# A change to a kernel

A Trainium2 kernel in raw Bass. Each change is traced through the code before it is run; then its result is given, and at the end why.

## The inputs

From the reference program:

~~~python
D_MODEL = 1024
BATCH = 1
SEQ = 256
DEPTH = 2
N_MIXERS = 4
N_HEADS = 8
HEAD_DIM = D_MODEL // N_HEADS
ROPE_THETA = 10000.0
Q_BLOCK = 128
HG_CHUNK = 64
DA_HALF = HEAD_DIM // 2
NSA_GROUPS = 2
NSA_HPG = N_HEADS // NSA_GROUPS
CMP_BLOCK = 32
CMP_STRIDE = 16
SLC_BLOCK = 64
SLC_TOPK = 16
WINDOW = 512
NSA_Q_BLOCK = 64
D_FF = 2816
N_EXPERTS = 8
TOP_K = 2
D_FF_EXPERT = 3584
MOE_BLOCK = 128
LN_EPS = 1e-5
NEG = -1e30
FORCE = 1e9
DEEPNORM_ALPHA = (2 * DEPTH) ** 0.25
DEEPNORM_BETA = (8 * DEPTH) ** -0.25
N_A_LAYERS = DEPTH // 2
N_B_LAYERS = DEPTH - N_A_LAYERS
CONV_WIDTH = 31
N_HEADS_2 = 16
HEAD_DIM_2 = D_MODEL // N_HEADS_2
D_FF_2 = 4 * D_MODEL
D_PLE = 256
EPS = 1e-6
NEG_BIG = -1e30
_drawn_inputs = setup_inputs
def setup_inputs(seed=0):
    out = dict(first_inputs(seed))
    for name, value in second_inputs(seed + 1).items():
        if name != "x":
            out[name + "_2"] = value
    return out
def setup_inputs(seed=0):
    import zlib
    import numpy as np
    out = dict(_drawn_inputs(seed))
    spreads = {}
    factors = {'hg_lb': 8.0,
     'hg_norm_g': 8.0,
     'da_norm_g': 8.0,
     'mix_norm_2': 3.388,
     'conv_b_pw1_2': 8.0,
     'conv_b_dw_2': 4.07,
     'conv_ln_g_2': 3.149,
     'conv_ln_b_2': 8.0,
     'conv_b_pw2_2': 2.697,
     'kv_norm_2': 6.17,
     'ple_norm_2': 8.0}
    for name, (base, spread) in spreads.items():
        noise = np.random.default_rng([zlib.crc32(name.encode()), seed]).standard_normal(out[name].shape)
        drawn = base * np.exp(spread * noise) if base else spread * noise
        out[name] = __import__('jax').numpy.asarray(drawn.astype(out[name].dtype))
    for name, factor in factors.items():
        out[name] = (out[name] * factor).astype(out[name].dtype)
    return out
~~~

## The kernel

This version passes the check below. Parts that the changes do not touch are left out, as marked.

~~~python
import math
from contextlib import ExitStack
import numpy as np
import concourse.bass as bass
from concourse import mybir
P = 128
D = 1024
SEQ = 256
NB = SEQ // P
KT = D // P
NH = 8
DEPTH = 2
# ... lines 13 to 18 left out
CONV = 31
# ... lines 20 to 26 left out
CH = KT * W
MAX_EXTRA = SEQ * 2 // (P + 1)
# ... lines 29 to 44 left out
def constant_table():
# ... lines 46 to 62 left out
    ang = (np.arange(SEQ, dtype=np.float32)[:, None] * inv[None, :]).astype(np.float32)
# ... lines 64 to 73 left out
class Plan:
    def __init__(self):
# ... lines 76 to 81 left out
        self.used = self.sums = 0
# ... lines 83 to 96 left out
    def use_project(self, chunks, g0):
        for i, c in enumerate(chunks):
            self.use(c, 0)
            self.use(c, 1, ("up", g0 + NB * (i + 1)))
    def use_mlp(self, chunks, down, g0):
        self.sums += NB
        for u in range(len(chunks) + 1):
# ... lines 104 to 106 left out
            if u >= 1:
                for x in down[u - 1]:
                    last = u == len(chunks) and x is down[u - 1][-1]
                    self.use(*x, ("acc", self.sums) if last else None)
    def use_out(self, c0):
        self.sums += NB
        for x in range(4):
            self.use(c0 + x // 2, x % 2, ("acc", self.sums) if x == 3 else None)
# ... lines 115 to 129 left out
def _program(nc, t, ctx):
    def sb(name, shape, dt=F32):
        return ctx.enter_context(nc.sbuf_tensor(name, shape, dt))
    def sem(name):
        return ctx.enter_context(nc.semaphore(name))
    acc = ctx.enter_context(nc.psum_tensor("acc", [P, 4, W], F32))
    up = ctx.enter_context(nc.psum_tensor("up", [P, 2, W], F32))
    tp = ctx.enter_context(nc.psum_tensor("tp", [P, 2, W], F32))
# ... lines 138 to 140 left out
    h = sb("h", [P, NB, D])
    xTh = sb("xTh", [P, KT, SEQ], F32R)
    xTl = sb("xTl", [P, KT, SEQ], F32R)
    big = sb("big", [P, H_END])
    rows = big[:, 0:2 * D]
# ... lines 146 to 152 left out
    arena = sb("arena", [P, 5, 2 * D])
    vecs = sb("vecs", [P, 10, KT])
    cols, rowcols = vecs[:, 0:7, :], vecs[:, 7:10, :]
    wdw = sb("wdw", [P, KT, CONV])
    wr = sb("wr", [P, KT, NE])
    wf = sb("wf", [P, KT, NH2])
    wrh, wrl = (sb(n, [P, KT, NE], F32R) for n in ("wrh", "wrl"))
    wfh, wfl = (sb(n, [P, KT, NH2], F32R) for n in ("wfh", "wfl"))
    bnd = sb("bnd", [P, 2, 6])
    mv = sb("mv", [P, NB, 2])
    sc = sb("sc", [P, NB, 8])
    ss = sb("ss", [P, NB, NH])
    rs = sb("rs", [P, NB, NH])
    lam = sb("lam", [P, 4 * 64 + 8])
    gn = sb("gn", [P, P])
    att = sb("att", [P, 2, 8])
    rt = sb("rt", [P, 16, NB, NE])
    ex = sb("ex", [P, 8, NE])
    slot = sb("slot", [P, NB, NE + MAX_EXTRA])
    gate = sb("gate", [P, NB, NE + MAX_EXTRA])
    extra = sb("extra", [P, 2 + MAX_EXTRA])
    extra_i = sb("extra_i", [P, 2 + MAX_EXTRA], I32)
    gs = sb("gs", [P, 1])
    fx = sb("fx", [P, 8, NB, NH2])
    ncT = sb("ncT", [P, SEQ])
    few = ncT
    bf = sb("bf", [P, NH2])
    ident = cst[:, C_ID:C_ID + P]
    aident = cst[:, C_AID:C_AID + P]
    ones = cst[:, C_ONES:C_ONES + P]
    tri = big[:, H_TRI:H_TRI + P]
    iota = cst[:, C_IOTA:C_IOTA + P]
    causal = cst[:, C_CAUS:C_CAUS + 2 * P]
    accb = acc[:, :, :].rearrange("p (b n) w -> p b (n w)", b=NB)
    lf, kT_, qT_, v_, o_ = (arena[:, i, :] for i in range(5))
    as_tm = lambda a: a.rearrange("p (b n) -> p b n", b=NB)
    as_cm = lambda a: a.rearrange("p (k n) -> p k n", k=KT)
    lf, v, o = as_tm(lf), as_tm(v_), as_tm(o_)
    qT, kT = as_cm(qT_), as_cm(kT_)
    flat = lambda a: a.rearrange("p a b -> p (a b)")
    hg_raw = flat(arena[:, 0:2, :])[:, 0:3 * D].rearrange("p (r n) -> p r n", r=3)
    lb, omlb = spare[:, 0:D], spare[:, D:2 * D]
    HG_SLOT = 7 % RING
    hgA, hgB = (ring[:, HG_SLOT, i * 2 * D:(i + 1) * 2 * D].rearrange("p (i s n) -> p i s n", i=2, s=8) for i in range(2))
    hgS = flat(half[:, :, :]).rearrange("p (s n) -> p s n", s=8)
    hgX = stage[:, 0, 0:P]
    hg_far = stage[:, 1, 0:2 * P].rearrange("p (i n) -> p i n", i=2)
    lev = hTh, hTl
    lfh, lfl = (a[:, :, :].rearrange("p k n -> p (k n)").rearrange("p (b n) -> p b n", b=NB) for a in (xTh, xTl))
    at_s = arena[:, 0, 0:D].rearrange("p (i c n) -> p i c n", i=2, c=2)
    at_p = arena[:, 0, D:2 * D].rearrange("p (i c n) -> p i c n", i=2, c=2)
    HALF_ROWS = [slice(0, 64), slice(64, P)]
    qz = [as_cm(a) for a in (qT_, spare)]
    onerow = lambda head: ident[:, head:head + 1].broadcast_to([P, P])
    xgh, xgl = xTh[:, :, 0:P], xTl[:, :, 0:P]
    y = as_tm(arena[:, 0, :])
    give_banks = [acc[:, 2, :], acc[:, 3, :], up[:, 0, :], up[:, 1, :]]
    yeh, yel = xTh[:, :, P:2 * P], xTl[:, :, P:2 * P]
    pick = arena[:, 2, 0:2 * P].rearrange("p (b n) -> p b n", b=NB)
    give = arena[:, 2, 2 * P:4 * P].rearrange("p (b n) -> p b n", b=NB)
    pickT = hTl[:, 1, 0:2 * P]
    PADC = CONV - 1
# ... lines 215 to 225 stand in the diff
    pe_Th, pe_Tl = (a[:, 0, :].rearrange("p (k n) -> p k n", k=2) for a in (hTh, hTl))
    def level_banks(n):
        return acc[:, 0:2, :] if n % 2 == 0 else tp[:, :, :]
    hg_cross = tp[:, 0, 0:P]
    def score_banks(n):
        return up if n % 2 == 0 else acc[:, 2:4, :]
    def ring_k(c, n=KT):
        return ring[:, c % RING, :].rearrange("p (k n) -> p k n", k=n)
    def ring_gu(c):
        return ring[:, c % RING, :].rearrange("p (k m n) -> p k m n", k=KT, m=2)
    pl = Plan()
    one = lambda n: [1] * n
    T_x = pl.take_turns(4)
    HG_CHUNKS = [0, 1, 4, 5, 2, 3, 6, 7]
    c_hg = pl.new_chunks(8, one(8))
    g_hg, t_hg = pl.take_steps([c < 4 for c in HG_CHUNKS for _ in range(NB)])
    pl.use_project([c_hg + i for i in range(8)], g_hg)
    T_hgo = pl.take_turns(4)
    c_hgo = pl.new_chunks(2, one(2))
    pl.use_out(c_hgo)
    T_ff = pl.take_turns(4)
    FF_UNITS = D_FF // HALF
    c_ff = pl.new_chunks(17, [1 if i % 3 == 2 or i == 16 else 2 for i in range(17)])
    ff_gu = [c_ff + 3 * (u // 2) + u % 2 for u in range(FF_UNITS)]
    ff_d = [c_ff + 3 * (u // 2) + (2 if u // 2 < FF_UNITS // 2 else 1) for u in range(FF_UNITS)]
    g_ff, t_ff = pl.take_steps([1] * (FF_UNITS * NB))
    pl.use_mlp(ff_gu, [[(ff_d[u], u % 2)] for u in range(FF_UNITS)], g_ff)
    T_da = pl.take_turns(4)
    c_da = pl.new_chunks(6, one(6))
    g_da, t_da = pl.take_steps([c < 4 for c in range(6) for _ in range(NB)])
    pl.use_project([c_da + i for i in range(6)], g_da)
    T_dao = pl.take_turns(4)
    c_dao = pl.new_chunks(2, one(2))
    pl.use_out(c_dao)
    T_moe = pl.take_turns(4)
    pl.chunk += -pl.chunk % RING
    EU = D_FFE // W
    before_moe = len(pl.halves)
    assert before_moe % SPLITS == 0
    c_after = pl.chunk
    FIRST, PASS = 4, 6 * EU
    LAST = NE - 1
    assert PASS % RAW == 0 and PASS % SPLITS == 0
    def counter(reg, first):
        def at(per, plus):
            n = first * per + plus
            return n if isinstance(reg, int) else reg * per + n
        return at
    half_no = lambda t, p: FIRST + 6 * (t - 1) + p if t else p
    def wait_count(eng, s, n):
        if not isinstance(n, int) or n > 0:
            eng.wait_ge(s, n)
    T_cv = pl.take_turns(4)
    c_pw1 = pl.new_chunks(4, [2] * 4)
    g_cv, t_cv = pl.take_steps([1] * 8)
    pl.use_project([c_pw1 + i for i in range(4)], g_cv)
    T_cback = pl.take_turns(4)
    T_cn = pl.take_turns(4)
    c_pw2 = pl.new_chunks(2, one(2))
    pl.use_out(c_pw2)
    after = []
# ... lines 287 to 294 left out
            d["T_q2"] = pl.take_turns(4)
            d["c_q"] = pl.new_chunks(2, one(2))
            d["g_q"], d["t_q"] = pl.take_steps([1] * 4)
            pl.use_project([d["c_q"] + c for c in range(2)], d["g_q"])
            d["T_o"] = pl.take_turns(4)
            d["c_o"] = pl.new_chunks(2, one(2))
            pl.use_out(d["c_o"])
        d["T_f"] = pl.take_turns(4)
        d["c_f"] = pl.new_chunks(16, one(16))
        d["g_ff"], d["t_ff"] = pl.take_steps([1] * 16)
        pl.use_mlp([d["c_f"] + 2 * u for u in range(8)],
                   [[(d["c_f"] + 2 * u + 1, x) for x in range(2)] for u in range(8)], d["g_ff"])
        d["T_p"] = pl.take_turns(1)
        d["T_g"] = pl.take_turns(4)
        d["c_p"] = pl.new_chunks(3, one(3))
        d["g_p"], _ = pl.take_steps([0] * 4)
        pl.use(d["c_p"], 0)
        pl.use_project([d["c_p"] + 1, d["c_p"] + 2], d["g_p"])
        after.append(d)
    w_ready = [sem(f"w_ready{s}") for s in range(RING)]
    s_hi = sem("s_hi")
    s_lo = sem("s_lo")
    s_used = sem("s_used")
    s_Th = sem("s_Th")
    s_cst = sem("s_cst")
    s_first = sem("s_first")
    s_big = sem("s_big")
    s_x = [sem(f"s_x{b}") for b in range(NB)]
    s_ident = sem("s_ident")
    s_small = sem("s_small")
    s_rowform = sem("s_rowform")
    s_turned_in = sem("s_turned_in")
    s_vecs = sem("s_vecs")
    s_gn = sem("s_gn")
    s_lb = sem("s_lb")
    s_rows = sem("s_rows")
    s_rows_free = sem("s_rows_free")
    s_pe = sem("s_pe")
    s_qz = sem("s_qz")
    s_ncz = sem("s_ncz")
    s_up = sem("s_up")
    s_act = sem("s_act")
    s_st = sem("s_st")
    s_T = sem("s_T")
    s_Te = sem("s_Te")
    s_acc = sem("s_acc")
    s_norm = sem("s_norm")
    s_nA = sem("s_nA")
    s_nD = sem("s_nD")
    d_ch = sem("d_ch")
    a_ch = sem("a_ch")
    s_lbA, s_lbD = sem("s_lbA"), sem("s_lbD")
    hg_m, hg_e, hg_ab, hg_s, hg_sm, hg_o, hg_sq, hg_og = (
        sem(n) for n in ("hg_decay", "hg_exp", "hg_scaled", "hg_scores", "hg_masked", "hg_out", "hg_square", "hg_gated"))
    at_S, at_sm, at_e, at_w, at_T, at_Te, at_O, at_sq, at_og = (
        sem(n) for n in ("at_scores", "at_masked", "at_exp", "at_weights", "at_turned", "at_copied", "at_out",
                         "at_square", "at_kept"))
    s_hn = sem("s_hn")
    s_rl, s_rp, s_ra, s_rd = sem("router_logits"), sem("router_places"), sem("router_act"), sem("router_done")
    moe = {n: sem(f"moe_{n}") for n in ("picked", "gath", "xgh", "xg", "turned", "pickT", "gate", "up", "act", "st", "T", "Th", "Te",
# ... lines 355 to 360 stand in the diff
    hg_lev = sem("hg_lev")
    hg_x = sem("hg_x")
    hg_fh, hg_fl = sem("hg_fh"), sem("hg_fl")
    s_few = sem("s_few")
    s_y = sem("s_y")
    s_over = sem("s_over")
    p_ch = sem("p_ch")
    s_out = sem("s_out")
    told_by = {"used": s_used, "up": s_up, "acc": s_acc}
    def raw_half(q):
        c, part = pl.halves[q]
        return ring[:, c % RING, part * (CH // 2):(part + 1) * (CH // 2)]
    block = ctx.enter_context(nc.Block())
    N_HGO, N_LN0, N_LN1, N_DAO, N_LN2 = (NB * i for i in range(5))
    N_RC = 6 * NB
    N_AFTER = []
    n = N_RC + NB
    N_CB = n
    n += NB
    for i in range(DEPTH):
        d = {}
        if i == 1:
            d["q"] = n
            n += NB
            d["o"] = n
            n += NB
        d["f"] = n
        n += NB
        d["g"] = n
        n += NB
        d["h"] = n
        n += NB
        N_AFTER.append(d)
    N_FIN = n
    A_HG, A_FF, A_DA = 0, NB, 2 * NB
    A_PW2 = 3 * NB
    A_F0, A_O1, A_F1 = 4 * NB, 5 * NB, 6 * NB
    @block.sync
    def _(sp):
        ld = lambda out, in_, s: sp.dma_start(out, in_).then_inc(s, 16)
        kp = lambda w: w.rearrange("(k p) n -> p k n", p=P)
        def wait_slot(c):
            if RING <= c < c_after or c >= c_after + RING:
                sp.wait_ge(s_lo, pl.last_half[c - RING] + 1)
        def cols_chunk(c, w, col):
            wait_slot(c)
            ld(ring_k(c), kp(w[:, col:col + W]), w_ready[c % RING])
        def pair_chunk(c, wa, wb, col):
            wait_slot(c)
            ld(ring_gu(c)[:, :, 0, :], kp(wa[:, col:col + HALF]), w_ready[c % RING])
            ld(ring_gu(c)[:, :, 1, :], kp(wb[:, col:col + HALF]), w_ready[c % RING])
        def rows_chunk(c, w, row, n):
            wait_slot(c)
            ld(ring_k(c, 4)[:, 0:n, :], kp(w[row:row + n * P, :]), w_ready[c % RING])
        for b in range(NB):
            ld(h[:, b, :], t["x"][0, b * P:(b + 1) * P, :], s_x[b])
            if b == 0:
                ld(ident, t["consts"][:, C_ID:C_ID + P], s_ident)
        for i, c in enumerate(HG_CHUNKS):
            if i == 0:
                for part, ready in enumerate((s_first, w_ready[0])):
                    ld(ring_k(c_hg)[:, 4 * part:4 * part + 4, :],
                       kp(t["hg_w_in"][part * (D // 2):(part + 1) * (D // 2), c * W:(c + 1) * W]), ready)
# ... lines 424 to 449 left out
        def load_gate_up(at, t_, ws, u):
            for i, w in enumerate(ws):
                for part in range(2):
                    load_half(at, t_, 2 * i + part, w, part * (D // 2), slice(u * W, (u + 1) * W), 4)
        def load_down(at, t_, p, w, u):
            for part in (1, 0) if u == 0 else (0, 1):
                load_half(at, t_, p + part, w, u * W + part * HALF, slice(0, D), 2, waits=u > 0 or part == 1)
# ... lines 457 to 479 left out
        for i in range(4):
            pair_chunk(c_pw1 + i, t["conv_w_pw1_2"][0][:, 0:D], t["conv_w_pw1_2"][0][:, D:2 * D], i * HALF)
        for i in range(2):
            cols_chunk(c_pw2 + i, t["conv_w_pw2_2"][0], i * W)
        for i, d in enumerate(after):
# ... lines 485 to 504 left out
    def _(pool):
# ... lines 506 to 514 left out
        def load_rows(*srcs):
            for i, s in enumerate(srcs):
                pool.dma_start(rows[:, i * D:(i + 1) * D], bc(s)).then_inc(s_rows, 16)
        with nc.allow_non_contiguous_dma(reason="small parameters"):
            pool.dma_start(gn[:, :], bc(t["hg_norm_g"])).then_inc(s_gn, 16)
            pool.wait_ge(hg_m, 1)
            small(lam[:, 0:256], bc(t["da_lam"].rearrange("a n -> (a n)")))
            small(wr[:, :, :], t["moe_w_router"][0].rearrange("(k p) n -> p k n", p=P))
            small(wf[:, :, :], t["w_kvf_2"][:, 2 * D:2 * D + NH2].rearrange("(k p) n -> p k n", p=P))
            small(bf[:, :], bc(t["b_f_2"]))
            def clear_halves(before):
                for c in range(2):
                    nc.gpsimd.memset(qz[c][HALF_ROWS[1 - c], :, :], 0.0).then_inc(s_qz, 1)
                    pool.wait_ge(s_qz, before + c + 1)
            pool.wait_ge(hg_o, NH * NB)
            load_rows(t["ln_g"][0, 0], t["ln_b"][0, 0])
            nc.gpsimd.memset(ncT[:, :], 0.0).then_inc(s_ncz, 1)
            pool.wait_ge(s_ncz, 1)
            pool.wait_ge(hg_og, NH * NB)
            clear_halves(0)
            for i, s in enumerate(((t["ln_g"][0, 1], t["ln_b"][0, 1]), (t["ln_g"][1, 0], t["ln_b"][1, 0]),
                                   (t["ln_g"][1, 1], t["ln_b"][1, 1]))):
                pool.wait_ge(s_rows_free, i + 1)
                load_rows(*s)
                if i == 0:
                    pool.dma_start(gn[:, :], bc(t["da_norm_g"])).then_inc(s_gn, 16)
                if i == 1:
                    pool.wait_ge(at_og, NH * NB)
                    for x, a in enumerate((t["mix_norm_2"][0], t["mix_norm_2"][1], t["kv_norm_2"], t["ffn_norm_2"][0],
                                           t["ffn_norm_2"][1], t["ple_norm_2"][0], t["ple_norm_2"][1], t["conv_b_dw_2"][0],
                                           t["conv_ln_g_2"][0], t["conv_ln_b_2"][0])):
                        pool.dma_start(vec_rows[x * KT:(x + 1) * KT, :], a.rearrange("(k p) -> k p", p=P)).then_inc(s_rowform, 16)
                    pool.dma_start(wdw_rows, t["conv_w_dw_2"][0]).then_inc(s_rowform, 16)
            chain = 0
            def link(ins):
                nonlocal chain
                chain += 1
                ins.then_inc(p_ch, 1)
                pool.wait_ge(p_ch, chain)
            def total(out, a):
                for n in (4, 2):
                    link(nc.gpsimd.tensor_tensor(a[..., 0:n], a[..., 0:n], a[..., n:2 * n], ALU.add))
                link(nc.gpsimd.tensor_tensor(out, a[..., 0:1], a[..., 1:2], ALU.add))
            over, rank = ex[:, 0, :], ex[:, 1, :]
            w2 = rt[:, 4]
            pool.wait_ge(s_cst, 16)
            pool.wait_ge(s_over, 1)
            link(nc.gpsimd.tensor_copy(rank, over))
            for e in range(1, NE):
                link(nc.gpsimd.tensor_tensor(rank[:, e:e + 1], rank[:, e - 1:e], over[:, e:e + 1], ALU.add))
            link(nc.gpsimd.tensor_copy(extra[:, 1 + MAX_EXTRA:2 + MAX_EXTRA], rank[:, NE - 1:NE]))
            link(nc.gpsimd.tensor_copy(extra[:, 0:1], cst[:, C_EVAL + LAST:C_EVAL + NE]))
            for j in range(MAX_EXTRA):
                oh, wk = ex[:, 2, :], rt[:, 12]
                ohw = oh.unsqueeze(1).broadcast_to([P, NB, NE])
                link(nc.gpsimd.tensor_scalar(oh, rank, float(j + 1), None, ALU.is_equal))
                link(nc.gpsimd.tensor_tensor(oh, oh, over, ALU.mult))
                link(nc.gpsimd.tensor_tensor(ex[:, 3, :], oh, cst[:, C_EVAL:C_EVAL + NE], ALU.mult))
                total(extra[:, 1 + j:2 + j], ex[:, 3, :])
                link(nc.gpsimd.tensor_tensor(wk, w2, ohw, ALU.mult))
                total(slot[:, :, NE + j:NE + j + 1], wk)
                link(nc.gpsimd.tensor_scalar(slot[:, :, NE + j], slot[:, :, NE + j], -1.0 - P, None, ALU.add))
                link(nc.gpsimd.tensor_tensor(wk, gate[:, :, 0:NE], ohw, ALU.mult))
                total(gate[:, :, NE + j:NE + j + 1], wk)
            link(nc.gpsimd.tensor_copy(extra_i[:, :], extra[:, :]))
            pool.sem_inc(s_rd, 1)
            pool.wait_ge(s_rows_free, 4)
# ... lines 582 to 587 stand in the diff
            pool.wait_ge(s_T, after[1]["T_o"] + 4)
            pool.dma_start(pe_tm, t["p_2"][1, 0].rearrange("(b p) n -> p b n", p=P)).then_inc(s_pe, 16)
    @block.scalar
    def _(act):
        f = nc.scalar.activation
        chain = 0
        def link(ins):
            nonlocal chain
            chain += 1
            ins.then_inc(a_ch, 1)
            act.wait_ge(a_ch, chain)
        def copy_turn(t_, out, in_):
            act.wait_ge(s_T, t_ + 1)
            f(out, in_, ACT.Copy).then_inc(s_Te, 1)
        nsplit, last_split = 0, before_moe
        def split(n=1):
            nonlocal nsplit
            for _ in range(n):
                q = nsplit
                if q == last_split:
                    return
                c, part = pl.halves[q]
                if q == 0:
                    act.wait_ge(s_first, 16)
                else:
                    act.wait_ge(w_ready[c % RING], pl.chunk_ready[c])
                if q >= SPLITS and not before_moe <= q < before_moe + SPLITS:
                    told, count = pl.told[q - SPLITS]
                    act.wait_ge(told_by[told], count)
                f(wh[:, q % SPLITS, :], raw_half(q), ACT.Copy).then_inc(s_hi, 1)
                nsplit += 1
        def turn_hi(tt, out, in_, **kw):
            act.wait_ge(s_T, tt + 1)
            f(out, in_, ACT.Copy, **kw).then_inc(s_Th, 1)
        def to_channels(t0, gain=None, blocks=range(NB)):
            for b in blocks:
                for q in range(2):
                    tt = t0 + 2 * b + q
                    dst = xTh[:, 4 * q:4 * q + 4, b * P:(b + 1) * P]
                    src = tp[:, tt % 2, :].rearrange("p (k n) -> p k n", k=4)
                    if gain is None:
                        turn_hi(tt, dst, src)
                    else:
                        act.wait_ge(s_T, tt + 1)
                        for k in range(4):
                            ins = f(dst[:, k, :], src[:, k, :], ACT.Copy, scale=cols[:, gain, 4 * q + k:4 * q + k + 1])
                        ins.then_inc(s_Th, 1)
        def step_copy(tt, dst, chunk, b, nk=4):
            copy_turn(tt, dst[:, nk * chunk:nk * chunk + nk, b * P:(b + 1) * P],
                      tp[:, tt % 2, 0:nk * P].rearrange("p (k n) -> p k n", k=nk))
        def step_copy_halves(tt, chunk, b):
            act.wait_ge(s_T, tt + 1)
            src = tp[:, tt % 2, :].rearrange("p (k n) -> p k n", k=4)
            for c, r in enumerate(HALF_ROWS):
                ins = f(qz[c][r, 4 * chunk:4 * chunk + 4, b * P:(b + 1) * P], src[r], ACT.Copy)
            ins.then_inc(s_Te, 1)
        acts = [0]
        def step_act(g, out, in_, func, **kw):
            act.wait_ge(s_up, g + 1)
            f(out, in_, func, **kw).then_inc(s_act, 1)
            acts[0] += 1
# ... lines 649 to 667 left out
        for i, c in enumerate(HG_CHUNKS):
# ... lines 669 to 774 left out
        f(few[0:NE, :], up[0:NE, 0, 0:SEQ], ACT.Copy).then_inc(s_few, 1)
        act.wait_ge(s_turned_in, 1)
        f(vecs[:, :, :], tp[:, 0, 0:10 * KT].rearrange("p (a k) -> p a k", k=KT), ACT.Copy).then_inc(s_vecs, 1)
        f(wdw[:, :, :], tp[:, 1, 0:KT * CONV].rearrange("p (k j) -> p k j", j=CONV), ACT.Copy).then_inc(s_vecs, 1)
# ... lines 779 to 873 left out
        act.wait_ge(s_vecs, 2)
        to_channels(T_cv, 0)
        split(2)
        for c in range(4):
            split()
            if c > 0:
                for b in range(NB):
                    step_copy(t_cv[NB * (c - 1) + b], uT[:, :, PADC:], c - 1, b, 2)
# ... lines 882 to 885 left out
        for b in range(NB):
            step_copy(t_cv[NB * 3 + b], uT[:, :, PADC:], 3, b, 2)
        def conv_sum(i):
            k = CV_PE[i]
            act.wait_ge(cv_tap, CONV * (i + 1))
            f(cT[:, k, :], up[:, k % 2, 0:SEQ], ACT.Identity, bias=rowcols[:, 0, k:k + 1]).then_inc(cv_sum, 1)
        for x in range(CONV * len(CV_PE)):
            if x >= DIAGS:
                act.wait_ge(cv_tap, x - DIAGS + 1)
            if x % CONV == DIAGS and x > CONV:
                conv_sum(x // CONV - 1)
            f(diag[:, x % DIAGS, :], ident, ACT.Copy, scale=wdw[:, CV_PE[x // CONV], x % CONV:x % CONV + 1]).then_inc(cv_diag, 1)
        conv_sum(len(CV_PE) - 1)
# ... lines 899 to 903 left out
        for b in range(NB):
            for q in range(2):
                tt = T_cn + 2 * b + q
                act.wait_ge(s_T, tt + 1)
                for k in range(4 * q, 4 * q + 4):
                    kk = slice((k % 4) * P, (k % 4 + 1) * P)
                    ins = f(stage[:, tt % 2, kk], tp[:, tt % 2, kk], ACT.Silu,
                            scale=rowcols[:, 1, k:k + 1], bias=rowcols[:, 2, k:k + 1])
# ... lines 912 to 915 left out
        for i, d in enumerate(after):
            if i == 1:
# ... lines 918 to 927 left out
                f(few[0:NH2, :], up[0:NH2, 0, 0:SEQ], ACT.Copy).then_inc(s_few, 1)
# ... lines 929 to 942 left out
                f(ncT[0:NH2, :], tp[0:NH2, 0, 0:SEQ], ACT.Copy, scale=-1.0).then_inc(f_ct, 1)
# ... lines 944 to 973 left out
    def _(dve):
# ... lines 975 to 989 left out
        def stats(b, src):
            for q in range(2):
                ins = V.bn_stats(bnd[:, q, :], src[:, q * W:(q + 1) * W])
# ... lines 993 to 995 left out
        def root(b, var, scale, eps):
            V.tensor_scalar(sc[:, b, 0:1], var, scale, eps, ALU.mult, ALU.add).then_inc(s_nD, 1)
# ... lines 998 to 1007 left out
        def layer_norm(src, a0=None, squares=False):
            nrows[0] += 32
            for b in range(NB):
                if a0 is not None:
                    dve.wait_ge(s_acc, a0 + b + 1)
                r = root(b, stats(b, src[:, b, :]), 1.0, LN_EPS)
                if b == 0:
                    dve.wait_ge(s_rows, nrows[0])
                link(V.scalar_tensor_tensor(h[:, b, :], src[:, b, :], mv[:, b, 0:1], rows[:, 0:D], ALU.subtract, ALU.mult))
                ins = V.scalar_tensor_tensor(h[:, b, :], h[:, b, :], r, rows[:, D:2 * D], ALU.mult, ALU.add)
# ... lines 1018 to 1039 left out
        def turn_lo(out, hi, in_):
            wait_turn()
            V.tensor_tensor(out, in_, hi.bitcast(F32), ALU.subtract).then_inc(s_Te, 1)
        def to_channels(t0, gain=None, src=None, blocks=range(NB)):
            for b in blocks:
                for q in range(2):
# ... lines 1046 to 1048 left out
                    x = (tp if src is None else src)[:, tt % 2, :].rearrange("p (k n) -> p k n", k=4)
                    if gain is None:
                        turn_lo(lo, hi, x)
                    else:
# ... lines 1053 to 1056 left out
                        ins.then_inc(s_Te, 1)
# ... lines 1058 to 1064 left out
        for i, c in enumerate(HG_CHUNKS):
            split()
            for b in range(NB):
# ... lines 1068 to 1073 left out
                if c in (2, 3):
                    cc = slice((c - 2) * W, (c - 1) * W)
                    link(V.tensor_tensor(hf, hf, omlb[:, cc], ALU.mult))
                    link(V.tensor_tensor(hf, hf, lb[:, cc], ALU.add))
                    link(V.tensor_scalar(st, hf, -1.0, 1.0, ALU.mult, ALU.add))
# ... lines 1079 to 1100 left out
            elif i == 2:
                dve.wait_ge(s_lbA, 1)
                link(V.tensor_tensor(lb, e3[:, 0, :], e3[:, 1, :], ALU.add))
                link(V.tensor_tensor(lb, lb, e3[:, 2, :], ALU.add))
                link(V.reciprocal(omlb[:, 0:W], lb[:, 0:W]))
            elif i == 3:
                link(V.reciprocal(omlb[:, W:D], lb[:, W:D]))
                link(V.tensor_tensor(lb, e3[:, 0, :], omlb, ALU.mult))
                link(V.tensor_scalar(omlb, lb, -1.0, 1.0, ALU.mult, ALU.add))
# ... lines 1110 to 1116 left out
        for n in range(NH * NB + 3):
            if n < NH * NB:
                j, b = n // NB, n % NB
                dve.wait_ge(hg_e, n + 1)
                if n == 0:
                    dve.wait_ge(s_Te, T_hgo)
# ... lines 1123 to 1150 left out
        def head_norms(k):
            link(V.tensor_scalar(rs[:, :, :], ss[:, :, :], 1.0 / P, LN_EPS, ALU.mult, ALU.add))
# ... lines 1153 to 1188 left out
        link(V.tensor_reduce(lam[:, 256:257], lr[:, 0, :], AX.X, ALU.add))
        link(V.tensor_reduce(lam[:, 257:258], lr[:, 2, :], AX.X, ALU.add))
# ... lines 1191 to 1193 left out
        link(V.tensor_scalar(lam[:, 259:260], lam[:, 258:259], -LAM_INIT, None, ALU.add))
# ... lines 1195 to 1206 left out
        for s in range(12):
# ... lines 1208 to 1211 left out
            src = up[:, g % 2, :]
            if c < 4:
                if s >= 2:
                    dve.wait_ge(s_T, t_da[s - 2] + 1)
                x = src.rearrange("p (u m n) -> p u m n", m=2, n=32)
# ... lines 1217 to 1223 left out
                link(V.tensor_tensor(dst[:, :, 1, :], tmp[:, 2], tmp[:, 3], ALU.add))
                dve.sem_inc(s_st, 1)
            else:
                V.tensor_copy(v[:, b, (c - 4) * W:(c - 3) * W], src).then_inc(s_st, 1)
# ... lines 1228 to 1240 left out
        for n in range(NA + 3):
            if n < NA:
# ... lines 1243 to 1247 left out
                masked = mark(V.scalar_tensor_tensor(at_s[:, n % 2, :, 0:w],
                                                     score_banks(n)[:, :, 0:w], 0.125,
                                                     causal[:, SEQ - w:SEQ].unsqueeze(1).broadcast_to([P, 2, w]),
                                                     ALU.mult, ALU.add))
# ... lines 1252 to 1258 left out
            if 1 <= n <= NA:
# ... lines 1260 to 1266 left out
                V.scalar_tensor_tensor(st, at_p[:, m % 2, 1, 0:w], a[:, 5:6], st, ALU.mult, ALU.add).then_inc(at_w, 1)
# ... lines 1268 to 1285 left out
        for mx, r, oh, wk, src in ((m1, r1, one1, w1, L), (m2, r2, one2, w2, w1)):
            link(V.tensor_reduce(mx, src, AX.X, ALU.max))
            link(V.tensor_tensor(oh, src, wide(mx), ALU.is_equal))
# ... lines 1289 to 1291 left out
            if oh is one1:
                link(V.tensor_scalar(wk, oh, NEG, None, ALU.mult))
                link(V.tensor_tensor(wk, wk, src, ALU.add))
        link(V.tensor_tensor(d21, m1, m2, ALU.subtract))
        link(V.tensor_tensor(tot, one1, one2, ALU.add))
# ... lines 1297 to 1299 left out
        link(V.tensor_scalar(d21, d21, -1.0, 1.0, ALU.mult, ALU.add))
        link(V.tensor_tensor(w1, one2, wide(d21), ALU.mult))
        link(V.tensor_tensor(gate[:, :, 0:NE], G, w1, ALU.add))
        dve.wait_ge(s_rl, 3)
        link(V.tensor_tensor(w2, tot, up[:, 1, 0:NB * NE].rearrange("p (b n) -> p b n", b=NB), ALU.mult))
        link(V.tensor_scalar(slot[:, :, 0:NE], w2, -1.0, None, ALU.add))
# ... lines 1306 to 1334 left out
        def add(at, n, bank):
# ... lines 1336 to 1338 left out
            V.tensor_tensor(yb, yb, bank, ALU.add).then_inc(moe["added"], 1)
        def expert(at, before, following, column):
            for t_ in range(1, EU + 1):
                adds = before is not None and t_ in (3, 4)
                if t_ < EU or following is not None:
                    for p in (2, 3):
# ... lines 1345 to 1347 left out
                        if adds:
                            n = 2 * (t_ - 3) + p - 2
                            add(before, n, acc[:, 2 + n % 2, :])
# ... lines 1351 to 1389 left out
        for n in range(4):
            add(final, n, give_banks[n])
# ... lines 1392 to 1394 left out
        def rms(dst, told):
            for b in range(NB):
# ... lines 1397 to 1401 left out
                r = root(b, sc[:, b, 2:3], 1.0 / D, RMS_EPS)
                V.tensor_scalar(dst[:, b, :], h[:, b, :], r, None, ALU.mult).then_inc(s_norm, 1)
        hn = o
        link(V.memset(uT[:, :, 0:PADC], 0.0))
        def tap(j, tiles):
            for k in tiles:
                src = uT[:, k, j:j + SEQ]
                if j == 0:
                    ins = V.tensor_scalar(cT[:, k, :], src, wdw[:, k, 0:1], rowcols[:, 0, k:k + 1], ALU.mult, ALU.add)
                else:
                    ins = V.scalar_tensor_tensor(cT[:, k, :], src, wdw[:, k, j:j + 1], cT[:, k, :], ALU.mult, ALU.add)
            link(ins)
        dve.wait_ge(s_vecs, 2)
# ... lines 1415 to 1421 left out
        for s in range(8):
# ... lines 1423 to 1427 left out
            link(V.tensor_tensor(hf.rearrange("p (m n) -> p m n", m=2), up[:, g % 2, :].rearrange("p (m n) -> p m n", m=2),
                                 r2[:, :, c * HALF:(c + 1) * HALF], ALU.add))
            dve.sem_inc(cv_n, 1)
            wait_act()
            if s >= 2:
                dve.wait_ge(s_T, t_cv[s - 2] + 1)
            V.tensor_tensor(stage[:, g % 2, 0:HALF], hf[:, 0:HALF], hf[:, HALF:W], ALU.mult).then_inc(s_st, 1)
            if b == NB - 1:
                split()
                if c >= 2:
                    dve.wait_ge(s_Te, t_cv[1] + 1)
                    for j in range(EARLY * (c - 2), EARLY * (c - 1)):
                        tap(j, CV_DVE[0:2])
        dve.sem_inc(s_rows_free, 1)
        dve.wait_ge(s_Te, T_cback)
        for j in range(CONV):
            tap(j, CV_DVE[2:] if j < 2 * EARLY else CV_DVE)
        dve.sem_inc(cv_dw, 1)
        for b in range(NB):
            dve.wait_ge(s_Te, T_cback + 2 * b + 2)
# ... lines 1448 to 1453 left out
        for b in range(NB):
            dve.wait_ge(s_acc, A_PW2 + b + 1)
            link(V.tensor_tensor(h[:, b, :], accb[:, b, :], rows[:, 0:D], ALU.add))
            tell()
        for i, d in enumerate(after):
            if i == 1:
# ... lines 1460 to 1476 left out
                for b in range(NB):
                    g = d["g_f"] + b
                    dve.wait_ge(s_up, g + 1)
                    V.tensor_tensor(fx[:, 0, b, :], up[:, g % 2, 0:NH2], bf[:, :], ALU.add).then_inc(s_st, 1)
# ... lines 1481 to 1501 left out
                for n in range(NA + 3):
                    if n < NA:
# ... lines 1504 to 1508 left out
                        for c in range(2):
                            ins = V.scalar_tensor_tensor(at_s[:, n % 2, c, 0:w], score_banks(n)[:, c, 0:w],
                                                         cb[:, b, 2 * j + c:2 * j + c + 1], causal[:, SEQ - w:SEQ],
                                                         ALU.add, ALU.add)
# ... lines 1513 to 1542 left out
            for s in range(4):
# ... lines 1544 to 1549 left out
                link(V.tensor_tensor(hb, hb, stage[:, g % 2, :], ALU.add))
# ... lines 1551 to 1557 left out
        for b in range(NB):
            r = root(b, sc[:, b, 2:3], 1.0 / D, RMS_EPS)
            V.scalar_tensor_tensor(o[:, b, :], h[:, b, :], r, rows[:, D:2 * D], ALU.mult, ALU.mult).then_inc(s_norm, 1)
    @block.tensor
    def _(pe):
        mm = nc.tensor.matmul
        def turn_bank(tt):
            if tt >= 2:
                pe.wait_ge(s_Te, tt - 1)
        def turn_rows(t0, src, ready):
            for b in range(NB):
                ready(b)
                for q in range(2):
                    tt = t0 + 2 * b + q
                    turn_bank(tt)
                    for k in range(4):
                        ins = nc.tensor.transpose(tp[:, tt % 2, k * P:(k + 1) * P],
                                                  src[:, b, (4 * q + k) * P:(4 * q + k + 1) * P], ident)
# ... lines 1576 to 1582 left out
        def few_columns(n, w_hi, w_lo, done):
            for k in range(KT):
                for i, (w, x) in enumerate(((w_hi, xTh), (w_lo, xTh), (w_hi, xTl))):
                    ins = mm(up[0:n, 0, 0:SEQ], w[:, k, :], x[:, k, :], start=(k == 0 and i == 0),
                             stop=(k == KT - 1 and i == 2))
# ... lines 1588 to 1594 left out
        def half_products(out, b, w, part, start=True):
            for k in range(4):
                x = 4 * part + k, slice(b * P, (b + 1) * P)
                ins = split_product(out, xTh[:, x[0], x[1]], xTl[:, x[0], x[1]], w[0][:, k, :], w[1][:, k, :],
                                    start and x[0] == 0, x[0] == KT - 1)
# ... lines 1600 to 1606 left out
        def xT_ready(b, t0):
            pe.wait_ge(s_Te, t0 + 2 * b + 2)
# ... lines 1609 to 1638 left out
        def out_product(t0):
# ... lines 1640 to 1648 left out
            for b in range(NB):
                for part, (q, w) in enumerate(halves):
# ... lines 1651 to 1656 left out
        def mlp(g0, ts, t0, tiles, down_halves, scale):
            units = len(ts) // NB
            def down(u, b, w, x, ready):
                if ready:
                    pe.wait_ge(s_Te, ts[NB * u + b] + 1)
# ... lines 1662 to 1684 left out
            for b in range(NB):
                for x, (q, w) in enumerate(halves):
# ... lines 1687 to 1696 left out
        for n in range(NH * NB + 2):
            if n < NH * NB:
                j, b = n // NB, n % NB
                pe.wait_ge(hg_fl, NB * (j // 4) + b + 1)
                if n == 1:
                    pe.wait_ge(s_Te, T_hgo)
# ... lines 1703 to 1780 left out
        pe.wait_ge(s_Te, T_dao)
# ... lines 1782 to 1796 left out
        pe.wait_ge(s_Te, T_moe + 4)
        pe.wait_ge(s_rowform, 11 * 16)
        nc.tensor.transpose(tp[:, 0, 0:10 * KT], vec_rows, ident[0:10 * KT, 0:10 * KT])
        for k in range(KT):
            ins = nc.tensor.transpose(tp[:, 1, k * CONV:(k + 1) * CONV], wdw_rows[:, k * P:(k + 1) * P], ident[0:CONV, 0:CONV])
# ... lines 1802 to 1821 left out
        def gate_up(at, t_, i, part):
            w_hi, w_lo = split_ready(at, t_, 2 * i + part, 4)
            for k in range(4):
                kk = 4 * part + k
                ins = split_product(up[:, i, :], xgh[:, kk, :], xgl[:, kk, :], w_hi[:, k, :], w_lo[:, k, :], kk == 0, kk == KT - 1)
# ... lines 1827 to 1853 left out
                                            t_ == 1 and kk == 0, t_ == EU and kk == 3)
                ins.then_inc(moe["down" if part else "used"], 1)
        def give_back(at, b, banks):
            pe.wait_ge(moe["pickT"], at(1, 1))
            for n, bank in enumerate(banks):
                mm(bank, pickT[:, b * P:(b + 1) * P], yeh[:, 4 * n:4 * n + 4, :], start=True, stop=False)
                mm(bank, pickT[:, b * P:(b + 1) * P], yel[:, 4 * n:4 * n + 4, :], start=False, stop=True).then_inc(moe["give"], 1)
        def turn_choice(at):
            for b in range(NB):
                nc.tensor.transpose(tp[:, 1, b * P:(b + 1) * P], pick[:, b, :], ident)
            for b in range(NB):
                ins = mm(tp[:, 1, 2 * P:2 * P + 1], give[:, b, :], ones[:, 0:1], start=(b == 0), stop=(b == NB - 1))
            ins.then_inc(moe["turned"], 1)
        def expert(at, before, following):
            for t_ in range(1, EU + 1):
                if t_ < EU or following is not None:
                    gate_products(at, t_, following if t_ == EU else None)
                turn_hidden(at, t_)
                if t_ < EU or following is not None:
                    up_products(at, t_)
                down_products(at, t_, 4 if t_ < EU or following is not None else 0, before)
                if t_ in (2, 3) and before is not None:
                    if t_ == 3:
                        pe.wait_ge(moe["added"], before(4, 6))
                    give_back(before, t_ - 2, give_banks[0:2])
                if t_ == 4:
                    turn_choice(at)
                if t_ == 5 and following is not None:
                    if before is not None:
                        pe.wait_ge(moe["added"], before(4, 8))
                    gather(following)
        start = counter(0, 0)
        pe.wait_ge(s_vecs, 2)
        gather(start)
        gate_products(start, 0, start)
        up_products(start, 0)
        expert(start, None, counter(0, 1))
        with pe.Fori(0, LAST - 1) as i:
            expert(counter(i, 1), counter(i, 0), counter(i, 2))
        pe.wait_ge(s_rd, 1)
        n_extra = pe.value_load(extra_i[0:1, 1 + MAX_EXTRA:2 + MAX_EXTRA], min_val=0, max_val=MAX_EXTRA)
        with pe.If(n_extra > 0):
            with pe.Fori(0, n_extra) as j:
                expert(counter(j, LAST), counter(j, LAST - 1), counter(j, NE))
        final = counter(n_extra, LAST)
        expert(final, counter(n_extra, LAST - 1), None)
        pe.wait_ge(moe["yel"], final(1, 1))
        pe.wait_ge(moe["added"], final(4, 4))
        for b in range(NB):
            give_back(final, b, give_banks[2 * b:2 * b + 2])
        turn_rows(T_cv, o, normed(N_RC))
        project(g_cv, t_cv, 4, T_cv, 2)
        pe.wait_ge(s_Te, T_cback)
        pe.wait_ge(s_st, g_cv + 8)
        for i, k in enumerate(CV_PE):
            if i >= 2:
                pe.wait_ge(cv_sum, i - 1)
            for j in range(CONV):
                x = CONV * i + j
                pe.wait_ge(cv_diag, x + 1)
# ... lines 1914 to 1919 stand in the diff
                tt = T_cback + 2 * b + q
                turn_bank(tt)
                for k in range(4):
                    ins = nc.tensor.transpose(tp[:, tt % 2, k * P:(k + 1) * P], cT[:, 4 * q + k, b * P:(b + 1) * P], ident)
                ins.then_inc(s_T, 1)
        residual(ident)
        turn_rows(T_cn, ctm, normed(N_CB))
        out_product(T_cn)
        for i, d in enumerate(after):
            if i == 1:
                turn_rows(d["T_q"], o, normed(N_AFTER[i]["q"]))
                project(d["g_kv"], d["t_kv"], 4, d["T_q"], 4)
                pe.wait_ge(s_st, d["g_f"])
                few_columns(NH2, wfh, wfl, f_L)
                pe.wait_ge(s_few, 2)
                for b in range(NB):
                    nc.tensor.transpose(up[:, (d["g_f"] + b) % 2, 0:NH2], few[0:NH2, b * P:(b + 1) * P],
                                        ident[0:NH2, 0:NH2]).then_inc(s_up, 1)
                turn_rows(d["T_q2"], o, lambda b: None)
                project(d["g_q"], d["t_q"], 2, d["T_q2"], 4)
                pe.wait_ge(f_D, 2)
                pe.wait_ge(s_Te, d["T_o"])
                lg = fx[:, 4]
                mm(up[:, 0, 0:NH2], tri, lg[:, 0, :], start=True, stop=True)
                mm(up[:, 0, NH2:2 * NH2], ones, lg[:, 0, :], start=True, stop=False)
                mm(up[:, 0, NH2:2 * NH2], tri, lg[:, 1, :], start=False, stop=True).then_inc(f_C, 1)
                pe.wait_ge(f_D, 3)
                for b in range(NB):
                    ins = nc.tensor.transpose(tp[0:NH2, 0, b * P:(b + 1) * P], fx[:, 5, b, :], ident)
                ins.then_inc(f_CT, 1)
                pe.wait_ge(f_ct, 1)
                pe.wait_ge(s_qz, 4)
                def fox_scores(n, j, b):
                    w = P * (b + 1)
                    for c in range(2):
                        out = score_banks(n)[:, c, 0:w]
                        mm(out, qz[c][:, j, b * P:(b + 1) * P], kT[:, j, 0:w], start=True, stop=False)
                        ins = mm(out, onerow(2 * j + c), ncT[:, 0:w], start=False, stop=True)
                    return ins
                def fox_turns(m, b):
                    for c in range(2):
                        for kb in range(b + 1):
                            at = (c * (b + 1) + kb) * P
                            ins = nc.tensor.transpose(tp[:, m % 2, at:at + P], at_p[:, m % 2, c, kb * P:(kb + 1) * P], ident)
                    return ins
                def fox_outs(m, j, b):
                    for c in range(2):
                        for kb in range(b + 1):
                            at = (c * (b + 1) + kb) * P
                            ins = mm(acc[:, m % 2, c * HD2:(c + 1) * HD2], half[:, m % 2, at:at + P],
                                     v[:, kb, (2 * j + c) * HD2:(2 * j + c + 1) * HD2], start=(kb == 0), stop=(kb == b))
                    return ins
                attention(NA, fox_scores, fox_turns, fox_outs)
                residual(ident, [1])
                turn_rows(d["T_o"], o, normed(N_AFTER[i]["o"]))
                residual(ident, [0])
                out_product(d["T_o"])
            turn_rows(d["T_f"], o, normed(N_AFTER[i]["f"]))
            mlp(d["g_ff"], d["t_ff"], d["T_f"], 4, 2, ident)
            pe.wait_ge(s_pe, 16 * (i + 1))
# ... lines 1980 to 1988 left out
            pe.wait_ge(s_Te, d["T_p"] + 1)
# ... lines 1990 to 2002 left out
def declare(nc, inputs):
# ... lines 2004 to 2010 left out
    t["out"] = nc.dram_tensor("out", (1, SEQ, D), F32, kind="ExternalOutput").ap()
# ... lines 2012 to 2019 left out
~~~

## The check

Each version is built for the chip and then run in the instruction-level simulator with its race detector on. The run must end, and the outputs must be finite and agree with the reference within bounds. A version can fail by a data race, a semaphore race, a deadlock, NaN or inf, wrong values, a read of memory that it has not written, or a refusal by the build. The simulator fills memory that was never written with NaN and refuses most reads of bytes that still belong to an earlier tile.

## Change 1, to the kernel above

~~~diff
--- before.py
+++ after.py
@@ -215,11 +215,12 @@
     uT = flat(arena[:, 0:2, :])[:, 0:KT * (SEQ + PADC)].rearrange("p (k n) -> p k n", k=KT)
     cT = as_cm(arena[:, 2, :])
     ctm = as_tm(arena[:, 3, :])
-    CV_DVE, CV_PE = range(4), range(4, KT)
+    CV_DVE, CV_POOL, CV_PE = [0, 1, 4], [2, 3], [5, 6, 7]
     DIAGS = 2 * D // P
     diag = arena[:, 3, :].rearrange("p (i n) -> p i n", i=DIAGS)
     EARLY = 6
     squares = arena[:, 3, D:2 * D]
+    cv_products = arena[:, 4, 0:D].rearrange("p (a i n) -> p a i n", a=2, i=2)
     vec_rows = arena[0:10 * KT, 2, D:D + P]
     wdw_rows = arena[0:CONV, 1, 0:D]
     pe_tm = arena[:, 3, 0:2 * D_PLE].rearrange("p (b n) -> p b n", b=NB)
@@ -355,6 +356,7 @@
                                       "hi", "lo", "used", "down", "yeh", "yel", "give", "added")}
     m_ready = [sem(f"moe_ready{r}") for r in range(RAW)]
     cv_dw, cv_n = sem("conv_done"), sem("conv_normed")
+    cv_pool, cv_product = sem("conv_pool_sums"), sem("conv_pool_products")
     cv_diag, cv_tap, cv_sum = sem("conv_diagonals"), sem("conv_taps"), sem("conv_sums")
     f_L, f_A, f_D, f_C, f_CT, f_ct = (sem(n) for n in ("f_logits", "f_act", "f_vec", "f_sum", "f_sumT", "f_sumT_sb"))
     s_wh, s_wl = sem("s_wh"), sem("s_wl")
@@ -582,6 +584,24 @@
             load_rows(t["conv_b_pw1_2"][0][0:D], t["conv_b_pw1_2"][0][D:2 * D])
             pool.wait_ge(s_rows_free, 5)
             load_rows(t["conv_b_pw2_2"][0], t["final_norm_2"])
+            pool.wait_ge(s_vecs, 2)
+            pool.wait_ge(s_Te, t_cv[3] + 1)
+            sums = cT[:, CV_POOL[0]:CV_POOL[0] + 2, :]
+            for j in range(CONV):
+                for i, k in enumerate(CV_POOL):
+                    src = uT[:, k, j:j + SEQ]
+                    if j == 0:
+                        ins = nc.gpsimd.tensor_scalar(cT[:, k, :], src, wdw[:, k, 0:1], rowcols[:, 0, k:k + 1], ALU.mult, ALU.add)
+                    else:
+                        if j > 2:
+                            pool.wait_ge(cv_pool, j - 2)
+                        ins = nc.gpsimd.tensor_scalar(cv_products[:, j % 2, i, :], src, wdw[:, k, j:j + 1], None, ALU.mult)
+                    ins.then_inc(cv_product, 1)
+                if j > 0:
+                    pool.wait_ge(cv_product, 2 * j + 2)
+                    if j > 1:
+                        pool.wait_ge(cv_pool, j - 1)
+                    nc.gpsimd.tensor_tensor(sums, sums, cv_products[:, j % 2, :, :], ALU.add).then_inc(cv_pool, 1)
             pool.wait_ge(s_T, T_cn + 4)
             clear_halves(2)
             pool.dma_start(pe_tm, t["p_2"][0, 0].rearrange("(b p) n -> p b n", p=P)).then_inc(s_pe, 16)
@@ -1914,6 +1934,7 @@
                 mm(up[:, k % 2, 0:SEQ], diag[:, x % DIAGS, :], uT[:, k, j:j + SEQ], start=(j == 0),
                    stop=(j == CONV - 1)).then_inc(cv_tap, 1)
         pe.wait_ge(cv_dw, 1)
+        pe.wait_ge(cv_pool, CONV * len(CV_POOL))
         pe.wait_ge(cv_sum, len(CV_PE))
         for b in range(NB):
             for q in range(2):
~~~

### Trace

1. The hunks in diff order.
 - Hunk 1: `CV_DVE` becomes [0, 1, 4], `CV_POOL` [2, 3], `CV_PE` [5, 6, 7]. A view `cv_products` is laid over `arena[:, 4, 0:D]`, shape [128, 2, 2, 256].
 - Hunk 2: two new semaphores, `cv_pool` and `cv_product`.
 - Hunk 3: GpSimd computes the depthwise sums for tiles 2 and 3 from `uT`, `wdw`, `rowcols` into `cT`, through `cv_products`, after waits on `s_vecs` and `s_Te`.
 - Hunk 4: TensorE gains `pe.wait_ge(cv_pool, CONV * len(CV_POOL))` before it turns `cT`.

2. Tile lists. [0, 1, 4] + [2, 3] + [5, 6, 7] covers 0..7 once each. The early taps use `CV_DVE[0:2]` = [0, 1], as range(4)[0:2] did. After `dve.wait_ge(s_Te, T_cback)`, `tap(j, CV_DVE[2:] if j < 2 * EARLY else CV_DVE)` gives tile 4 for j = 0..11 and all three for j = 12..30. Tiles 0 and 1 receive j = 0..11 early (c = 2 gives 0..5, c = 3 gives 6..11). Every tile gets all 31 taps.

3. TensorE's share. Banks `up[:, k % 2]` for k = 5, 6, 7 are 1, 0, 1. Does i = 2 overwrite bank 1 before i = 0 is evacuated? `if i >= 2: pe.wait_ge(cv_sum, i - 1)` asks for 1, which is `conv_sum(0)` on k = 5. ScalarE issues it at x = 47, since 47 % 31 = 16 and 47 > 31, and it needs `cv_tap` >= 31. At x = 47 the ring wait `cv_tap >= 32` is met by taps that need only diagonals 0..31. Entry to bank 1 is after `pe.wait_ge(s_st, g_cv + 8)`. At the end, three `conv_sum` calls give `cv_sum` = 3 = `len(CV_PE)`. The count agrees.

4. The view `cv_products`. Elements: 2 * 2 * 256 = 1024 = D, a legal split. The bytes belong to `o` (arena slot 4). Last earlier readers: `turn_rows(T_cv, o, normed(N_RC))`. GpSimd first does `pool.wait_ge(s_Te, t_cv[3] + 1)`, and turn `t_cv[3]` follows all four T_cv turns in the PE stream, each evacuated before that count. So the reads of `o` are over. The printed conv part uses arena 2 and 3 (`cT`, `ctm`, `diag`, `squares`); the next printed reader of `o` is in the `after` loop, past the convolution. Lines around 1448 are left out and cannot be checked for `o`.

5. Inputs of GpSimd. `uT` tiles 2, 3 are written by `step_copy(t_cv[NB * (c - 1) + b], uT[:, :, PADC:], c - 1, b, 2)` with chunk 1, thus turns t_cv[2] and t_cv[3], and the wait is t_cv[3] + 1. ScalarE does these copies in order. The left pad is `link(V.memset(uT[:, :, 0:PADC], 0.0))`, linked to completion before VectorE's later `s_st` increments, which feed the turns that reach t_cv[3]; so the pad is ordered too. `wdw` and `rowcols` come with `s_vecs` >= 2. `vec_rows` in arena 2 starts at column D, while `cT` tiles 2, 3 occupy columns 512..1023; no overlap, and its transpose is over anyway.

6. Operand legality. The GpSimd operands are all SBUF fp32, none in PSUM, so the Trainium skill's PSUM page is respected. The scalars are [P, 1] columns. `sums` is `cT[:, 2:4, :]`, shape [128, 2, 256], equal to `cv_products[:, j % 2, :, :]`. Nothing illegal appears.

7. GpSimd ordering by hand. The Trainium skill's GPSIMD page warns that consecutive Pool instructions are no barrier between cores.
 - j = 0: two writes to `cT`, `cv_product` = 2; no add.
 - j = 1: two products in buffer 1, `cv_product` = 4; wait 4, which also covers the j = 0 writes; add raises `cv_pool` to 1.
 - j = 2: products in buffer 0, never read before; wait 6; wait `cv_pool` >= 1; add, `cv_pool` to 2.
 - j = 3: `pool.wait_ge(cv_pool, 1)` frees buffer 1 (read by the add of j = 1); products, wait 8, wait `cv_pool` >= 2, add, to 3.
 - j = 15: wait 13, the add of j = 13 used buffer 1; wait 32; wait 14; add, to 15.
 - j = 30: wait 28; wait 62 on `cv_product`; wait 29; add, `cv_pool` to 30.
 Each wait names a count reachable only by the intended increments, since each add is issued after the one before it has completed. No race here.

8. Final values. `cv_product` receives 31 * 2 = 62 increments. `cv_pool` receives one per pass with j > 0, and the only line is `nc.gpsimd.tensor_tensor(sums, ...).then_inc(cv_pool, 1)`: 30 in all. The add covers both tiles in one instruction, so there is no factor of two.

9. The consumer. `pe.wait_ge(cv_pool, CONV * len(CV_POOL))` asks for 31 * 2 = 62. Could anything else raise `cv_pool`? The semaphore is created in this change, and the diff has no other increment; unseen unchanged lines cannot name it. The 62 is the final count of `cv_product`, a different semaphore. So `cv_pool` stops at 30 and TensorE never passes.

10. Who is held behind it. TensorE does not issue the T_cback transposes. GpSimd goes on to `pool.wait_ge(s_T, T_cn + 4)`, and those turns come from TensorE after the blocked line. VectorE stops at `dve.wait_ge(s_Te, T_cback + 2 * b + 2)`, and ScalarE, in the T_cn loop at the latest, stops at `act.wait_ge(s_T, tt + 1)`. No engine can supply the missing 32.

11. GpSimd start. `pool.wait_ge(s_rows_free, 5)` precedes the new block; VectorE's printed `dve.sem_inc(s_rows_free, 1)` after the eight steps does not depend on the new work. So the block is reached and 30 is actually attained.

12. Weighing. The lists, the buffer reuse and the GpSimd waits hold. The wait on TensorE asks for 62 of a semaphore that ends at 30 on every schedule, so the forecast is a hang at `pe.wait_ge(cv_pool, ...)`, with no earlier fault found in the printed lines.

Verdict before the run: it deadlocks (chance of passing: 2 in 100).

### Result

The version deadlocked.

~~~text
DeadlockException: Deadlock detected!
simulate(): machine quiescent with 31 timeline(s) still parked — deadlock:
  core 0 I-1051: parked on SemWait { wait: SyncWait { sync_type: semaphore, id: 104, ant_name: Some("s_lo"), wait_mode: sem_ge_imm, wait_value: Some(81), wait_reg: None }, receive_overhead_ns: 0 }
  core 0 I-13521: parked on SemWait { wait: SyncWait { sync_type: semaphore, id: 189, ant_name: Some("conv_pool_sums"), wait_mode: sem_ge_imm, wait_value: Some(62), wait_reg: None }, receive_overhead_ns: 12 }
  core 0 I-1518: parked on SemWait { wait: SyncWait { sync_type: semaphore, id: 127, ant_name: Some("s_T"), wait_mode: sem_ge_imm, wait_value: Some(82), wait_reg: None }, receive_overhead_ns: 35 }
  core 0 I-3391: parked on SemWait { wait: SyncWait { sync_type: semaphore, id: 127, ant_name: Some("s_T"), wait_mode: sem_ge_imm, wait_value: Some(75), wait_reg: None }, receive_overhead_ns: 8 }
[cut]
~~~

## Trying a fix

Step 9 found this fault: the message's `conv_pool_sums` is `cv_pool`, and 62 is the wait of I-13521, likely TensorE's new line, against 30 adds. The repair must ask for `CONV - 1`; that wait is the only wrong count, since each add covers both tiles.

~~~diff
--- before.py
+++ after.py
@@ -1935,5 +1935,5 @@
                    stop=(j == CONV - 1)).then_inc(cv_tap, 1)
         pe.wait_ge(cv_dw, 1)
-        pe.wait_ge(cv_pool, CONV * len(CV_POOL))
+        pe.wait_ge(cv_pool, CONV - 1)
         pe.wait_ge(cv_sum, len(CV_PE))
         for b in range(NB):
~~~

The wait now asks for 30, the count after the last add. That add follows every earlier add and all 62 product increments, so both tiles of `cT` are complete when TensorE turns them. The risk is what the deadlock hid: the later reuse of `o` and `uT`, left-out lines around 1448, and slightly different rounding. The printed reuse lies behind TensorE's wait, so a pass is likely. Chance of passing: 90 in 100.

The patched version passed the check.

TensorE's new line is the only printed wait for 62 of `cv_pool`; GpSimd's own waits on it ask for at most 29. The run confirms that a wait for 30 ends the deadlock and that the values agree, though the patched version was not run on a chip. The patch cures the fault: TensorE still waits for the last add, and nothing of the change is given up. Counting one increment per tile was not tested. The forecast's left-out lines around 1448 brought no second fault in this run.

## Why change 1 failed

The deciding rule comes from the code: a wait above the total of all increments cannot be met. Before the change VectorE summed tiles 2 and 3 itself, and `pe.wait_ge(cv_dw, 1)` covered them. A chip run (not run) would hang too; the Trainium skill's hang page names unsatisfiable semaphore waits as a cause.

The trace in hindsight. Steps 8 and 9 decided it, and their counts hold.

Step 4 is false where it says "The printed conv part uses arena 2 and 3". `uT` also lies in `arena[:, 0:2, :]`. Arena 4, which `cv_products` occupies, is still untouched by it, so nothing turns on this.

Steps 4 and 10 rested partly on left-out lines: other users of `o` around the norm, and where ScalarE stops. The patched version's pass, with the same GpSimd loop and view, settles the doubts about `o`, the operands and the buffer reuse for the checker only.

To carry over. When a change adds a wait on a semaphore, or changes what raises one, count by hand the increments that can come before the wait, allowing for skipped first passes and for instructions that cover several tiles at once, and compare that total with the wait.
